# A change to a kernel

A Trainium2 kernel in Tile. Each change is traced through the code before it is run; then its result is given, and at the end why.

## The inputs

From the reference program:

~~~python
D_MODEL = 2048
BATCH = 1
SEQ = 512
DEPTH = 1
DEC_BATCH = 8
DEC_SEQ = 4
PAST_LEN = 4096
PAGE_SIZE = 128
MIX_WIDTH = D_MODEL
ATTN_WIDTH = MIX_WIDTH // 2
POOL_WIDTH = MIX_WIDTH - ATTN_WIDTH
HEAD_DIM = 64
N_HEADS_A = ATTN_WIDTH // HEAD_DIM
DILATED_CONFIGS = ((128, 1), (512, 4), (2048, 16))
MAX_WINDOW = max(w for w, _ in DILATED_CONFIGS)
BLOCK = 128
POOL_WINDOWS = (2, 4, 8, 16)
N_POOL_GROUPS = len(POOL_WINDOWS)
POOL_GROUP_DIM = POOL_WIDTH // N_POOL_GROUPS
POOL_STATE = max(POOL_WINDOWS) - 1
NUM_BUCKETS = 32
MAX_DISTANCE = MAX_WINDOW
D_FF = -(-8 * D_MODEL // (3 * 256)) * 256
IN_COLS = 3 * ATTN_WIDTH + POOL_WIDTH
EPS = 1e-6
kernel_name = "hymba_dilated_pool_decoder_step"
_drawn_inputs = setup_inputs
def setup_inputs(seed: int = 0) -> dict:
    key = jax.random.key(seed)
    ks = jax.random.split(key, 16)
    win_cache = min(MAX_WINDOW, PAST_LEN)
    nrm = jax.random.normal
    f32 = jnp.float32
    return {
        "x_prompt": nrm(ks[0], (BATCH, SEQ, D_MODEL), f32),
        "x_sample": nrm(ks[1], (DEC_BATCH, DEC_SEQ, D_MODEL), f32),
        "cache_k": nrm(ks[2], (DEPTH, DEC_BATCH, win_cache, N_HEADS_A, HEAD_DIM), f32),
        "cache_v": nrm(ks[3], (DEPTH, DEC_BATCH, win_cache, N_HEADS_A, HEAD_DIM), f32),
        "state_pool": nrm(ks[4], (DEPTH, DEC_BATCH, POOL_STATE, POOL_WIDTH), f32),
        "rel_bias": 0.5 * nrm(ks[5], (NUM_BUCKETS, N_HEADS_A), f32),
        "norm_mix": 1.0 + 0.05 * nrm(ks[6], (DEPTH, D_MODEL), f32),
        "w_in": nrm(ks[7], (DEPTH, D_MODEL, IN_COLS), f32) * D_MODEL ** -0.5,
        "w_pool": nrm(ks[8], (DEPTH, N_POOL_GROUPS, POOL_GROUP_DIM, POOL_GROUP_DIM), f32) * POOL_GROUP_DIM ** -0.5,
        "pool_scale": 1.0 + 0.05 * nrm(ks[9], (DEPTH, POOL_WIDTH), f32),
        "w_out": nrm(ks[10], (DEPTH, MIX_WIDTH, D_MODEL), f32) * MIX_WIDTH ** -0.5,
        "norm_ffn": 1.0 + 0.05 * nrm(ks[11], (DEPTH, D_MODEL), f32),
        "w_gate": nrm(ks[12], (DEPTH, D_MODEL, D_FF), f32) * D_MODEL ** -0.5,
        "w_up": nrm(ks[13], (DEPTH, D_MODEL, D_FF), f32) * D_MODEL ** -0.5,
        "w_down": nrm(ks[14], (DEPTH, D_FF, D_MODEL), f32) * D_FF ** -0.5,
        "norm_final": 1.0 + 0.05 * nrm(ks[15], (D_MODEL,), f32),
    }
def setup_inputs(seed=0):
    import zlib
    import numpy as np
    out = dict(_drawn_inputs(seed))
    spreads = {}
    factors = {}
    for name, (base, spread) in spreads.items():
        noise = np.random.default_rng([zlib.crc32(name.encode()), seed]).standard_normal(out[name].shape)
        drawn = base * np.exp(spread * noise) if base else spread * noise
        out[name] = __import__('jax').numpy.asarray(drawn.astype(out[name].dtype))
    for name, factor in factors.items():
        out[name] = (out[name] * factor).astype(out[name].dtype)
    return out
~~~

## The kernel

This version passes the check below. Parts that the changes do not touch are left out, as marked.

~~~python
import math
from collections import deque
from contextlib import ExitStack
import numpy as np
import concourse.bass as bass
import concourse.tile as tile
from concourse import mybir
F32 = mybir.dt.float32
F32R = mybir.dt.float32r
AF = mybir.ActivationFunctionType
ALU = mybir.AluOpType
AX = mybir.AxisListType
PSUM = bass.MemoryType.PSUM
DRAM = bass.MemoryType.DRAM
P = 128
DM = 2048
KT = DM // P
SEQ = 512
DB, DT = 8, 4
NS = DB * DT
TOK = SEQ + NS
HALF = TOK // 2
H, DH = 16, 64
FF = 5632
NFF = FF // P
NB = 32
WC = 2048
EPS = 1e-6
NEG = -1.0e30
CONFIGS = ((128, 1), (512, 4), (2048, 16))
POOL_W = (2, 4, 8, 16)
PST = 15
KEYS = [i for i in range(WC - 512) if i % 16 < DT] + list(range(WC - 512, WC))
NK = len(KEYS)
NJ = NK // P
NL = NK + NS
HL = NL // 2
NK1 = HL - NS
PIECE = 2048
U_ORDER = [6, 7, 4, 5, 2, 3, 0, 1]
CHUNK = 12
F_ORDER = list(range(12)) + list(range(22, 34)) + list(range(12, 21)) + list(range(34, 37)) + [21] + list(range(37, 44))
def bucket(d):
    if d < NB // 2:
        return max(d, 0)
    v = np.log(np.float32(d) / np.float32(NB // 2)) / np.float32(math.log(WC / (NB // 2))) * np.float32(NB // 2)
    return min(NB // 2 + int(v), NB - 1)
def mult(d):
    return sum(1 for w, s in CONFIGS if 0 <= d <= w and d % s == 0)
def split12(x):
    m, e = np.frexp(np.float64(x))
    hi = np.ldexp(np.round(m * 4096) / 4096, e)
    return np.float32(hi), np.float32(np.float64(x) - hi)
def constants():
    c = {}
# ... lines 56 to 94 left out
    c["ident"] = np.eye(P, dtype=np.float32)
    return c
class Stream:
    def __init__(self, nc, pool, units, width, ahead_dma, ahead_prep, held):
        self.nc, self.pool, self.units, self.width = nc, pool, units, width
        self.ahead_dma, self.ahead_prep, self.held = ahead_dma, ahead_prep, held
        self.nd = self.nh = self.np = self.nu = 0
        self.lead = 1
        self.raw, self.parts = {}, {}
    def load(self, upto):
        while self.nd < min(len(self.units), upto):
            ap = self.units[self.nd]
            t = self.pool.tile([P, self.width, P], F32, tag="raw", name="raw", bufs=self.ahead_dma)
            self.nc.sync.dma_start(t[:, :ap.shape[1]], ap)
            self.raw[self.nd] = (t, ap.shape[1])
            self.nd += 1
    def prep(self, upto):
        nc = self.nc
        bufs = self.ahead_prep + self.held + 1
        upto = min(len(self.units), upto)
        while self.np < upto:
            while self.nh < min(len(self.units), self.np + 1 + self.lead):
                self.load(self.nh + 1)
                t, n = self.raw.pop(self.nh)
                hi = self.pool.tile([P, self.width, P], F32R, tag="whi", name="whi", bufs=bufs)
                nc.scalar.activation(hi[:, :n], t[:, :n], AF.Copy)
                self.parts[self.nh] = (t, hi, n)
                self.nh += 1
            t, hi, n = self.parts[self.np]
            lo = self.pool.tile([P, self.width, P], F32R, tag="wlo", name="wlo", bufs=bufs - 1)
            nc.vector.tensor_sub(lo[:, :n], t[:, :n], hi[:, :n].bitcast(F32))
            self.parts[self.np] = (hi, lo, n)
            self.np += 1
    def next(self):
        self.prep(self.nu + 1 + self.ahead_prep)
        self.load(self.np + self.ahead_dma)
        return self.take()
    def take(self):
        r = self.parts.pop(self.nu)
        self.nu += 1
        return r
def program(ctx, tc, a):
    nc = tc.nc
    ctx.enter_context(tc.manual_schedule())
    def pool(name, side="left", **k):
        return tc.tile_pool(name=name, bufs=1, side=side, **k)
    cst = ctx.enter_context(pool("cst"))
    dr = ctx.enter_context(tc.tile_pool(name="dr", bufs=1, space=DRAM))
    pacc = ctx.enter_context(tc.tile_pool(name="pacc", bufs=1, space=PSUM))
    dma = nc.sync.dma_start
    gains = cst.tile([P, 3, KT], F32, name="gains")
    nc.scalar.dma_start(gains, a["gains"])
    ident = cst.tile([P, P], F32, name="ident")
    nc.scalar.dma_start(ident, a["ident"])
    ones = cst.tile([P, 1], F32, name="ones")
    nc.gpsimd.memset(ones, 1.0 / DM)
    fd = dr.tile([H, 640], F32, name="fd")
    mixd = [dr.tile([P, TOK], F32, name=f"mixd{i}") for i in range(KT)]
    x1d = [dr.tile([P, TOK], F32, name=f"x1d{i}") for i in range(KT)]
    def two(t):
        return t.rearrange("p (a b) -> p a b", a=2)
    def acc_tile():
        return pacc.tile([P, 2, 512], F32, tag="acc", name="acc", bufs=2)
    def mm3(acc, wh, wl, xh, xl, i, kt, start, stop):
        for h in range(2):
            c = slice(h * HALF, (h + 1) * HALF)
            o = acc[:, h, :HALF]
            nc.tensor.matmul(o, wh[:, i, :], xh[:, kt, c], start=start, stop=False)
            nc.tensor.matmul(o, wh[:, i, :], xl[:, kt, c], start=False, stop=False)
            nc.tensor.matmul(o, wl[:, i, :], xh[:, kt, c], start=False, stop=stop)
    eps = cst.tile([P, 1], F32, name="eps")
    nc.gpsimd.memset(eps, EPS)
    first = cst.tile([P, 1], F32, name="first")
    nc.scalar.activation(first, eps, AF.Copy)
    def inv_rms_steps(pool, ssum, banks, out=None):
        n = ssum.shape[1]
        full = n // P
        cols = [k * P for k in range(full)] + ([n - P] if n % P else [])
        m = banks[0][:, :len(cols)]
        for k, c in enumerate(cols):
            nc.tensor.matmul(m[:, k:k + 1], ssum[:, c:c + P], ones[:, :1], start=True, stop=True)
        yield
        v, s, r = (pool.tile([P, len(cols)], F32, name=x, tag=x) for x in ("rv", "rs", "rr"))
        nc.scalar.activation(s, m, AF.Sqrt, bias=eps)
        nc.vector.tensor_scalar(v, m, EPS, None, op0=ALU.add)
        nc.vector.reciprocal(r, s)
        nc.vector.tensor_mul(s, r, r)
        nc.vector.scalar_tensor_tensor(s, s, -0.5, v, op0=ALU.mult, op1=ALU.mult)
        nc.vector.scalar_tensor_tensor(r, s, 1.5, r, op0=ALU.add, op1=ALU.mult)
        yield
        yield
        for k, c in enumerate(cols):
            f = k * P
            w = min(P, n - f)
            o = banks[1][:, f:f + w] if f + w <= 512 else banks[0][:, :w]
            nc.tensor.matmul(o, r[:, k:k + 1].to_broadcast([P, P]), ident[:, f - c:f - c + w], start=True, stop=True)
        yield
        if out is not None:
            nc.vector.tensor_copy(out[:, :512], banks[1])
            nc.vector.tensor_copy(out[:, 512:], banks[0][:, :n - 512])
    def inv_rms(*args):
        for _ in inv_rms_steps(*args):
            pass
    UW = 4
    NU = KT // UW
# ... lines 200 to 218 left out
    hH = hp_.tile([P, KT, TOK], F32R, name="hH")
    hL = hp_.tile([P, KT, TOK], F32R, name="hL")
    rinv = hp_.tile([P, TOK], F32, name="rinv")
    ep = pa.enter_context(pool("ep"))
    psx = ExitStack()
    pS = psx.enter_context(tc.tile_pool(name="pS", bufs=1, space=PSUM))
    qT, kT, vT, spl = {}, {}, {}, {}
    def q_out(hp, acc):
        qT[hp] = ep.tile([P, TOK], F32, name="qT", tag="tA")
        nc.vector.scalar_tensor_tensor(two(qT[hp]), acc[:, :, :HALF], DH ** -0.5, two(rinv), op0=ALU.mult, op1=ALU.mult)
    def k_out(hp, acc):
        kT[hp] = ep.tile([P, TOK], F32, name="kT", tag="tB")
        nc.vector.tensor_mul(two(kT[hp]), acc[:, :, :HALF], two(rinv))
        dma(a["k"][hp], kT[hp])
    def project(acc):
        for u in range(NU):
            wh, wl, _ = ws.next()
            for i in range(UW):
                kt = UW * u + i
                mm3(acc, wh, wl, hH, hL, i, kt, kt == 0, kt == KT - 1)
                yield
    accq, acck = acc_tile(), acc_tile()
    with pool("st", side="right") as sp:
        rb33 = sp.tile([NB + 1, H], F32, name="rb33")
        nc.gpsimd.memset(rb33, 1.0)
        nc.scalar.dma_start(rb33[:NB], a["rel_bias"])
        c33 = sp.tile([NB + 1, 640], F32, name="c33")
        nc.scalar.dma_start(c33, a["c33"])
        f_sb = ep.tile([H, 640], F32, name="f_sb", tag="pm")
        ssum = sp.tile([P, TOK], F32, name="ssum")
        xts = [None] * KT
        def load_x(lo, hi):
            for kt in range(lo, hi):
                xts[kt] = sp.tile([P, TOK], F32, name="xt", tag="xt", bufs=KT)
                dma(xts[kt], a["xT"][kt])
        def norm_step(kt):
            x = xts[kt]
            gcol = gains[:, 0, kt:kt + 1]
            nc.scalar.activation(hH[:, kt, :], x, AF.Copy, scale=gcol)
            nc.vector.scalar_tensor_tensor(hL[:, kt, :], x, gcol, hH[:, kt, :].bitcast(F32), op0=ALU.mult,
                                           op1=ALU.subtract)
        def square_step(kt):
            if kt == 0:
                nc.scalar.activation(ssum, xts[kt], AF.Square)
            else:
                sq = sp.tile([P, TOK], F32, name="sq", tag="sq", bufs=2)
                nc.scalar.activation(sq, xts[kt], AF.Square)
                nc.vector.tensor_add(ssum, ssum, sq)
        load_x(0, 1)
        ws.load(2)
        load_x(1, 4)
        ws.load(4)
        load_x(4, 8)
        ws.lead = 0
        norm_step(0)
        ws.prep(2)
        norm_step(1)
        ws.load(6)
        load_x(8, 12)
        for u in range(NU):
            wq, wk = ws.take(), ws.take()
            for i in range(UW):
# ... lines 281 to 285 left out
                if i >= 2:
                    ws.prep(2 * u + 1 + i)
                    ws.load(2 * u + 5 + i)
                if kt == 3:
                    load_x(12, KT)
                for acc, w in ((accq, wq), (acck, wk)):
                    mm3(acc, w[0], w[1], hH, hL, i, kt, kt == 0, kt == KT - 1)
                if kt == 8:
                    fps = pS.tile([P, 512], F32, tag="S", name="fps")
# ... lines 295 to 302 left out
        accv = pS.tile([P, 2, 512], F32, tag="samp", name="accv")
        racc = [pS.tile([P, 512], F32, tag=t, name="racc") for t in "ST"]
        rms = inv_rms_steps(sp, ssum, racc, rinv)
        for i, _ in enumerate(project(accv)):
            if i < 8:
                square_step(8 + i)
# ... lines 309 to 315 left out
    at = ra.enter_context(pool("at", side="right"))
# ... lines 317 to 323 left out
    NBUF = 3
    loaded = deque()
    state = {"n": 0}
    rb4 = at.tile([P, H], F32, name="rb4")
    delta = at.tile([P, DT], F32, name="delta")
    bohR = at.tile([P, NL], F32R, name="bohR")
    browR = at.tile([16, NL], F32R, name="browR")
    selR = at.tile([16, P], F32R, name="selR")
    vmask = at.tile([P, 4, P], F32, name="vmask")
    sel64 = at.tile([P, 64], F32, name="sel64")
    btH = at.tile([P, 4, P], F32R, name="btH")
    btL = at.tile([P, 4, P], F32R, name="btL")
    qz = [at.tile([P, 2, 160], F32, name=f"qz{i}") for i in range(4)]
    qd = [at.tile([P, 2, 32], F32, name=f"qd{i}") for i in range(4)]
    kn = [at.tile([P, NS], F32, name=f"kn{i}") for i in range(4)]
    vn = [at.tile([P, P], F32, name=f"vn{i}") for i in range(4)]
    pt7 = at.tile([P, P], F32, name="pt7")
    rbH = at.tile([P, H], F32R, name="rbH")
    rbL = at.tile([P, H], F32R, name="rbL")
    kvp = [ra.enter_context(pool("kvp", side="right"))]
    def load_piece():
        n = state["n"]
        if n < len(pieces) and len(loaded) < NBUF:
            src = pieces[n]
            t = kvp[0].tile([P, PIECE], F32, tag="kv", name="kv", bufs=NBUF)
            w = src.shape[1] * src.shape[2]
            v = t[:, :w].rearrange("p (c k) -> p c k", c=src.shape[1])
            dma(v, src)
            loaded.append(v)
            state["n"] = n + 1
    for t in qz + qd + vn + [pt7]:
        nc.gpsimd.memset(t, 0.0)
    def setup_steps():
        for t in range(DT):
            dma(rb4[t * NB:(t + 1) * NB], a["rel_bias"])
        dma(delta, a["delta"])
        stage = kvp[0].tile([P, PIECE], F32, tag="kv", name="kv", bufs=NBUF)
# ... lines 361 to 386 left out
    def v_out(hp, acc):
        vT[hp] = at.tile([P, TOK], F32, name="vT", tag="vT", bufs=2)
        nc.vector.tensor_mul(two(vT[hp]), acc[:, :, :HALF], two(rinv))
        dma(a["v"][hp], vT[hp])
    ths = {}
    def bias_load(hp):
        ths[hp] = []
        for s in range(2):
            t = at.tile([P, SEQ], F32, name="th", tag=f"th{s}")
            dma(t, bass.AP(tensor=fd.tensor, offset=fd.offset + (2 * hp + s) * 640, ap=[[1, P], [1, SEQ]]))
            ths[hp].append(t)
    bias_load(0)
    def spread(hp):
        q, k = qT.pop(hp), kT.pop(hp)
        p = hp % 4
        for hl in range(2):
            r = slice(64 * hl, 64 * hl + 64)
            qs = q[r, SEQ:].rearrange("p (h b t) -> p h b t", h=2, b=4)
            z = qz[p][r].rearrange("p h (b c) -> p h b c", b=4)[:, :, :, 4 * hl:4 * hl + 4]
            nc.vector.tensor_copy(z, qs)
            d = qd[p][r].rearrange("p h (b c) -> p h b c", b=4)[:, :, :, 4 * hl:4 * hl + 4]
            nc.vector.tensor_copy(d, qs)
        nc.vector.tensor_copy(kn[p], k[:, SEQ:])
        spl[hp] = q, k
    def prompt_steps(hp):
        v = vT.pop(hp)
        qk = spl.pop(hp)
        qh, kh, ql, kl = (at.tile([P, SEQ], F32R, name=n, tag=n) for n in ("qh", "kh", "ql", "kl"))
        tiles4 = lambda t: t.rearrange("p (a b) -> p a b", a=4)
# ... lines 416 to 421 left out
        nc.vector.tensor_sub(kl, qk[1][:, :SEQ], kh.bitcast(F32))
        th = ths.pop(hp)
        pt = pS.tile([P, 4, P], F32, tag="S", name="tps")
        for j in range(4):
            nc.tensor.transpose(pt[:, j], v[:, j * P:(j + 1) * P], ident)
        vtok = at.tile([P, 4, P], F32, name="vtok", tag="vtok")
        nc.vector.tensor_copy(vtok, pt)
        yield
        pt = pS.tile([P, 4, P], F32, tag="T", name="tps")
# ... lines 431 to 433 left out
        ptt = [at.tile([P, 3, SEQ], F32, name="ptt", tag=f"ptt{s}") for s in range(2)]
        probs, sms = {}, {}
        def scores(i):
            w = (i + 1) * P
            c = slice(i * P, (i + 1) * P)
            ps = [pS.tile([P, 512], F32, tag=t, name="S") for t in "ST"]
            for k, (q, x) in enumerate(((qh, kh), (qh, kl), (ql, kh))):
                for s in range(2):
                    r = slice(64 * s, 64 * s + 64)
                    nc.tensor.matmul(ps[s][:, :w], q[r, c], x[r, :w], start=(k == 0), stop=(k == 2))
            for s in range(2):
                prob = at.tile([P, SEQ], F32, name="prob", tag="prob", bufs=4)
                sm = at.tile([P, 4], F32, name="sm", tag="sm", bufs=4)
                nc.vector.tensor_tensor_reduce(prob[:, :w], ps[s][:, :w], th[s][:, SEQ - w:], 1.0, NEG, op0=ALU.add,
                                               op1=ALU.max, accum_out=sm[:, 0:1])
                nc.vector.tensor_scalar(sm[:, 1:2], sm[:, 0:1], -1.0, None, op0=ALU.mult)
                nc.scalar.activation(prob[:, :w], prob[:, :w], AF.Exp, bias=sm[:, 1:2], accum_out=sm[:, 2:3])
                probs[2 * i + s], sms[2 * i + s] = prob, sm
        def scaled(n):
            w = (n // 2 + 1) * P
            sm = sms.pop(n)
            nc.vector.reciprocal(sm[:, 3:4], sm[:, 2:3])
            nc.vector.tensor_scalar(probs[n][:, :w], probs[n][:, :w], sm[:, 3:4], None, op0=ALU.mult)
        def turned(n):
            i, s = divmod(n, 2)
            prob = probs.pop(n)
            pt = pS.tile([P, 4, P], F32, tag="ST"[s], name="tps")
            for j in range(i + 1):
                nc.tensor.transpose(pt[:, j], prob[:, j * P:(j + 1) * P], ident)
            m = min(i + 1, 3)
            nc.vector.tensor_copy(ptt[s][:, :m, i * P:(i + 1) * P], pt[:, :m])
            if i == 3:
                nc.scalar.activation(ptt[s][:, 1, :P], pt[:, 3], AF.Copy)
# ... lines 467 to 481 left out
        po = pS.tile([P, 512], F32, tag="S", name="O")
# ... lines 483 to 489 left out
        m = at.tile([P, SEQ], F32, name="mp", tag="mp")
# ... lines 491 to 493 left out
    def sample_steps(g):
        ps = pS.tile([P, 2, 512], F32, tag="samp", name="SS")
# ... lines 496 to 516 left out
        sm = at.tile([P, 4], F32, name="sm", tag="sms", bufs=2)
        prob = at.tile([P, NL], F32, name="sprob", tag="sprob")
# ... lines 519 to 529 left out
        ptr = at.tile([P, NJ, P], F32, name="ptr", tag="ptr")
        for half in range(2):
            pt = pS.tile([P, 4, P], F32, tag="T", name="tps")
# ... lines 533 to 544 left out
        pot = pS.tile([P, 2, 512], F32, tag="samp", name="SO")
# ... lines 546 to 559 left out
        vm = at.tile([P, 4, P], F32, name="vm", tag="vm")
# ... lines 561 to 566 left out
        m = at.tile([P, 64], F32, name="ms", tag="ms")
# ... lines 568 to 572 left out
    PAD = 16
    psc = ep.tile([P, 8], F32, name="psc")
    rcnt = ep.tile([P, 16], F32, name="rcnt")
    sts = {}
    def state_load(ft):
        sts[ft] = ep.tile([P, DB, PST], F32, name="st", tag="st")
        dma(sts[ft], a["state"][:, ft])
    def u_out(ft, acc):
        g, w = ft // 2, POOL_W[ft // 2]
        st = sts.pop(ft)
        u = ep.tile([P, PAD + TOK], F32, name="u", tag="tA")
        nc.gpsimd.memset(u[:, :PAD], 0.0)
        nc.vector.tensor_mul(two(u[:, PAD:]), acc[:, :, :HALF], two(rinv))
        dma(a["pp"][ft], u[:, PAD + SEQ - PST:PAD + SEQ])
        yield
        uc = ep.tile([P, DB, PST + DT], F32, name="uc", tag="uc")
        nc.vector.tensor_copy(uc[:, :, :PST], st)
        nc.vector.tensor_copy(uc[:, :, PST:], u[:, PAD + SEQ:].rearrange("p (b t) -> p b t", b=DB))
        n = u_order.index(ft) + 1
        if n < len(u_order):
            state_load(u_order[n])
        dma(a["sp"][ft], uc[:, :, DT:])
        yield
        z = ep.tile([P, TOK], F32, name="z", tag="tB")
        cur, sh, lvl = u, 1, 0
        while sh < w:
            lo = PAD - (w - 2 * sh)
            nxt = ep.tile([P, PAD + SEQ], F32, name="ps", tag=f"ps{lvl % 2}")
# ... lines 601 to 609 left out
        while sh < w:
            lo = PST - (w - 2 * sh)
            nxt = ep.tile([P, DB, PST + DT], F32, name="ss", tag=f"ss{lvl % 2}")
# ... lines 613 to 617 left out
        if ft % 2 == 0:
            zH[g] = ep.tile([P, 2, TOK], F32R, name="zH", tag="zH")
            zL[g] = ep.tile([P, 2, TOK], F32R, name="zL", tag="zL")
# ... lines 621 to 623 left out
    def pool_load(g):
        wpp[g] = ep.tile([P, 2, 256], F32, name="wpr", tag="wpr")
        dma(wpp[g], a["w_pool"][:, g])
    def pool_weights(g):
        raw = wpp[g]
        wH = ep.tile([P, 2, 256], F32R, name="wpH", tag="wpH")
        wL = ep.tile([P, 2, 256], F32R, name="wpL", tag="wpL")
        nc.scalar.activation(wH, raw, AF.Copy)
        nc.vector.tensor_sub(wL, raw, wH.bitcast(F32))
        wpp[g] = (wH, wL)
    def pool_out(g, psum, done):
        wH, wL = wpp.pop(g)
        for _ in range(2):
            yield
        for n in range(2):
            m = ep.tile([P, TOK], F32, name="pm", tag="pm")
            for h in range(2):
                o = psum[0].tile([P, 512], F32, tag="ST"[h] if psum[1] == 1 else "T", name="pout", bufs=psum[1])[:, :HALF]
# ... lines 642 to 650 left out
                yield
    def run(gen, n=10 ** 6):
        r = 0
        for _ in range(n):
            r = next(gen, -1)
            if r == -1:
                return -1
        return r or 0
    def finish(queue):
        while queue:
            run(queue.pop())
    SPAN = 3 * KT
    S_FROM, S_TO = 2 * SPAN, 28 * KT
    S_STEPS, P_STEPS = 4 * 16, 36
# ... lines 665 to 668 left out
    def tick(lo, hi):
        clock["d"] += 1
        d = clock["d"]
        if d < S_FROM and d % 3 == 0:
            run(setup, 1)
        if d == S_FROM:
            run(setup)
        while prompt and clock["p"] < (d - lo) * P_STEPS / (hi - lo):
            clock["p"] += 1
            if run(prompt[0], 1) < 0:
                prompt.pop()
        while samples and clock["s"] < (d - S_FROM) * S_STEPS / (S_TO - S_FROM):
            r = run(samples[0], 1)
            if r < 0:
                samples.popleft()
            elif r == 0:
                break
            clock["s"] += 1
    for hp in range(8):
        for out in (q_out, k_out, v_out):
            acc = accv
            if hp:
                acc = acc_tile()
                for _ in project(acc):
                    tick(SPAN * hp, SPAN * hp + SPAN - 2)
            if hp or out is v_out:
                out(hp, acc)
        finish(prompt)
        clock["p"] = 0
        spread(hp)
        prompt.append(prompt_steps(hp))
        if hp % 2:
            samples.append(sample_steps(hp // 2))
    pool_load(u_order[0] // 2)
    state_load(u_order[0])
    dma(psc, a["pool_scale"])
    dma(rcnt, a["rcnt"])
    def to_dram(kt, m):
        dma(mixd[kt], m)
    def mix_in(kt, t):
        nc.scalar.activation(mH[:, kt], t, AF.Copy)
        nc.vector.tensor_sub(mL[:, kt], t, mH[:, kt].bitcast(F32))
    staged = deque()
    def mix_load():
        if mixes:
            kt = mixes.popleft()
            t = mx.tile([P, TOK], F32, name="mst", tag="mt", bufs=5)
            dma(t, mixd[kt])
            staged.append((kt, t))
    pb = ExitStack()
    ctx_b = ctx.enter_context(ExitStack())
    mixes = deque()
    pools = deque()
    pp = [pS, 1]
    for n, ft in enumerate(u_order):
        if n == 6:
            finish(prompt)
            while samples:
                run(samples.popleft())
            ra.close()
            psx.close()
            mx = ctx_b.enter_context(pool("mx", side="right"))
            mp = pb.enter_context(pool("mp", side="right"))
            mH = mp.tile([P, KT, TOK], F32R, name="mH")
            mL = mp.tile([P, KT, TOK], F32R, name="mL")
            pp[:] = [pb.enter_context(tc.tile_pool(name="pw", bufs=1, space=PSUM)), 2]
            mixes.extend(list(range(8)) + [8 + f for f in u_order[:4]])
            for _ in range(4):
                mix_load()
        acc = acc_tile()
        for i, _ in enumerate(project(acc)):
            tick(8 * SPAN, 8 * SPAN + 3 * KT)
            if pools and run(pools[0], 1) < 0:
                pools.popleft()
            if staged and i % 2 and (n > 6 or i > 5):
                mix_in(*staged.popleft())
                mix_load()
        if n % 2 == 0:
            pool_weights(ft // 2)
        elif n < 7:
            pool_load(u_order[n + 1] // 2)
        pools.append(u_out(ft, acc))
        run(pools[0], 1)
        if n % 2:
            pools.append(pool_out(ft // 2, pp, to_dram if n < 4 else mix_in))
    m_order = list(range(8)) + [8 + f for f in u_order]
    HK = KT // 2
    B11, B21, T2, T1, T3, T4 = range(6)
    bH = bL = None
    HF = NFF // 2
    class Winograd:
        P1, P2, P6, P5, P7, P4, P3 = range(7)
        ORDER = (P2, P6, P5, P7, P1, P4, P3)
        def __init__(self, pairs, raw, ops, sums, out):
            self.pairs, self.raw, self.ops, self.sums, self.out = pairs, raw, ops, sums, out
            seq = [(0, self.P1)]
            for i in range(len(pairs)):
                for p in self.ORDER:
                    seq.append((i + 1, p) if p == self.P1 else (i, p))
            self.seq = [x for x in seq if x[0] < len(pairs)]
            self.np = self.nh = self.nl = 0
            self.q, self.s, self.parts, self.bank, self.cp = {}, {}, {}, {}, {}
            self.later = deque()
        def load(self, upto):
            while self.nl < min(upto, len(self.pairs)):
                i = self.nl
                for what in ("a11", "a12", "s1", "s3", "a22"):
                    for u in range(2):
                        self.load_unit(i, what, u)
                self.nl += 1
        def load_unit(self, i, what, u):
            if (i, what, u) in self.q:
                return
            pool, tag, bufs = self.raw[{(0, "a12"): "a11", (1, "a11"): "a12"}.get((i, what), what)]
            t = pool.tile([P, UW, P], F32, name=what, tag=tag, bufs=bufs)
            w, n0, n1 = self.pairs[i]
            def part(r, c):
                k = (HK if c == 2 else 0) + UW * u
                return w[n1 if r == 2 else n0][:, k:k + UW, :]
            terms = {"a11": ((1, 1),), "a12": ((1, 2),), "a22": ((2, 2),), "s1": ((2, 1), (2, 2)),
                     "s3": ((2, 1), (1, 1))}[what]
            dma(t, part(*terms[0]))
            for x in terms[1:]:
                nc.gpsimd.dma_start(t, part(*x), accum_op=ALU.add)
            self.q[i, what, u] = t
        def prep(self, upto):
            upto = min(upto, 2 * len(self.seq))
            while self.np < upto:
                while self.nh < min(2 * len(self.seq), self.np + 2) and self.ready(self.nh):
                    self.high()
                x, hi = self.parts[self.np]
                lo = wpa.tile([P, UW, P], F32R, tag="wlo", name="wlo", bufs=4)
                nc.vector.tensor_sub(lo, x, hi.bitcast(F32))
                self.parts[self.np] = (hi, lo)
                self.np += 1
        def ready(self, n):
            (i, p), u = self.seq[n // 2], n % 2
            return p in (self.P1, self.P2) or i < self.nl
        def high(self):
            if True:
                (i, p), u = self.seq[self.nh // 2], self.nh % 2
                r = lambda what: self.q[i, what, u]
                new = lambda tag: self.sums.tile([P, UW, P], F32, name=tag, tag=tag, bufs=2)
                if p == self.P1:
                    x = r("a11")
                elif p == self.P2:
                    x = r("a12")
                elif p == self.P6:
                    x = self.s[i, u] = new("s2")
                    nc.vector.tensor_add(x, r("s1"), self.q.pop((i, "a11", u)))
                elif p == self.P5:
                    x = self.q.pop((i, "s1", u))
                elif p == self.P7:
                    x = self.q.pop((i, "s3", u))
                elif p == self.P4:
                    x = self.q.pop((i, "a22", u))
                else:
                    x = new("s4")
                    nc.vector.tensor_add(x, self.q.pop((i, "a12", u)), self.s.pop((i, u)))
                hi = wpa.tile([P, UW, P], F32R, tag="whi", name="whi", bufs=5)
                nc.scalar.activation(hi, x, AF.Copy)
                self.parts[self.nh] = (x, hi)
                self.nh += 1
        def run(self, between=None):
            for n, (i, p) in enumerate(self.seq):
                if p == self.P1:
                    self.load(i + 2)
                name = {self.P2: "Y", self.P5: "Z", self.P3: "Z"}.get(p, "X")
                start = p in (self.P1, self.P2, self.P5)
                if start:
                    self.bank[i, name] = pC.tile([P, 512], F32, name=name, tag=name, bufs=2 if name == "X" else 1)
                o = self.bank[i, name][:, :HALF]
                bh, bl = self.ops(p)
                for u in range(2):
                    self.prep(2 * n + u + 3)
                    ahead = self.nh - 1
                    if self.later and self.seq[ahead // 2][1] not in (self.P6, self.P7, self.P3):
                        self.later.popleft()()
                    wh, wl = self.parts.pop(2 * n + u)
                    for j in range(UW):
                        k = UW * u + j
                        first, last = start and k == 0, k == HK - 1
                        nc.tensor.matmul(o, wh[:, j], bh[:, k], start=first, stop=False, skip_group_check=True)
                        nc.tensor.matmul(o, wh[:, j], bl[:, k], start=False, stop=False, skip_group_check=True)
                        nc.tensor.matmul(o, wl[:, j], bh[:, k], start=False, stop=last, skip_group_check=True)
                if between:
                    between(n)
                self.out(self, i, p, o)
    fc = ExitStack()
    pC = None
    gd = [dr.tile([P, 2, TOK], F32, name=f"gd{i}") for i in range(HF)]
    pairs = [(a[w], p, p + HF) for p in range(HF) for w in ("w_gate", "w_up")]
    raws = {"a11": (wpa, "raw", 4)}
    ops = {}
    cur = {}
    def ff_out(wn, i, p, o):
        if p == wn.P1:
            cur[i] = (fp if i % 4 == 0 else mx).tile([P, 2, TOK], F32, name="gu", tag="h" if i % 2 == 0 else "t")
        r = cur[i]
        c = lambda x, y: r[:, x, y * HALF:(y + 1) * HALF]
        if p in (wn.P1, wn.P6, wn.P7):
            t = fp.tile([P, HALF], F32, name="cp", tag=f"cp{p}")
            nc.scalar.activation(t, o, AF.Copy)
            wn.cp[i, p] = t
        if p == wn.P2:
            nc.vector.tensor_add(c(0, 0), o, wn.cp.pop((i, wn.P1)))
        elif p == wn.P7:
            nc.vector.scalar_tensor_tensor(c(1, 1), wn.bank[i, "Z"][:, :HALF], -1.0, wn.cp.pop((i, wn.P7)),
                                           op0=ALU.mult, op1=ALU.subtract)
        elif p == wn.P4:
            nc.scalar.activation(c(1, 0), o, AF.Copy, scale=-1.0)
        elif p == wn.P3:
            nc.vector.tensor_add(c(0, 1), o, wn.cp.pop((i, wn.P6)))
            for n in range(2):
                wn.later.append(lambda n=n: nc.vector.tensor_mul(r[:, n], r[:, n], rinv2))
            if i % 2 == 0:
                wn.later.append(lambda: nc.scalar.activation(r, r, AF.Silu))
            else:
                g = cur.pop(i - 1)
                del cur[i]
                for n in range(2):
                    wn.later.append(lambda n=n: nc.vector.tensor_mul(g[:, n], g[:, n], r[:, n]))
                wn.later.append(lambda: dma(gd[i // 2], g))
    xs = {}
    nts = [nt for i in range(HK) for nt in (i, i + HK)]
    def load_x2(n):
        if n < KT:
            xs[n] = mx.tile([P, TOK], F32, name="xr", tag="mt", bufs=5)
            dma(xs[n], a["xT"][nts[n]])
    later = deque()
    def flush(n=10 ** 6):
        while later and n:
            later.popleft()()
            n -= 1
    wn = Winograd(pairs, raws, lambda p: ops[p], None, ff_out)
    load_x2(0)
    for n, nt in enumerate(nts):
        load_x2(n + 1)
        acc = acc_tile()
        for u in range(NU):
            wh, wl, _ = ws.next()
            flush(3)
            if n == KT - 1 and u == 0:
                for w in ("a11", "a12"):
                    wn.load_unit(0, w, 0)
                    wn.load_unit(0, w, 1)
            if n == KT - 1 and u == NU - 1:
                wn.prep(2)
            for i in range(UW):
                j = UW * u + i
                if pools and run(pools[0], 1) < 0:
                    pools.popleft()
                mm3(acc, wh, wl, mH, mL, i, m_order[j], j == 0, j == KT - 1)
        if bH is None:
            assert not pools
            pa.close()
            bp = ctx_b.enter_context(pool("bp"))
            bH = [bp.tile([P, HK, HALF], F32R, name=f"bH{i}", tag=f"bH{i}") for i in range(6)]
            bL = [bp.tile([P, HK, HALF], F32R, name=f"bL{i}", tag=f"bL{i}") for i in range(6)]
            rinv2 = bp.tile([P, TOK], F32, name="rinv2")
            ssum2 = bp.tile([P, TOK], F32, name="ssum2")
        if n == KT - 1:
            wn.prep(3)
        x1 = mx.tile([P, TOK], F32, name="x1", tag="mt", bufs=5)
        nc.vector.tensor_add(two(x1), acc[:, :, :HALF], two(xs.pop(n)))
        dma(x1d[nt], x1)
        if n % 2 == 0:
            h = mx.tile([P, 2, TOK], F32, name="h", tag="h")
        later.append(lambda n=n, nt=nt, h=h, x1=x1:
                     nc.scalar.activation(h[:, n % 2], x1, AF.Copy, scale=gains[:, 1, nt:nt + 1]))
        def square(n=n, x1=x1):
            if n == 0:
                nc.scalar.activation(ssum2, x1, AF.Square)
            else:
                sq = mx.tile([P, TOK], F32, name="sq2", tag="mt", bufs=5)
                nc.scalar.activation(sq, x1, AF.Square)
                later.append(lambda: nc.vector.tensor_add(ssum2, ssum2, sq))
        later.append(square)
        if n % 2:
            t = mx.tile([P, 4, HALF], F32, name="t", tag="t")
            q = lambda i, j, h=h: h[:, i, j * HALF:(j + 1) * HALF]
            subs = [(q(0, 0), 1.0, q(0, 1)), (q(1, 1), -1.0, t[:, 0]), (q(1, 1), 1.0, q(0, 1)), (q(1, 0), -1.0, t[:, 1])]
            xs6 = [q(0, 0), q(1, 0), t[:, 1], t[:, 0], t[:, 2], t[:, 3]]
            k = n // 2
            high = lambda b, k=k, x=xs6: nc.scalar.activation(bH[b][:, k], x[b], AF.Copy)
            low = lambda b, k=k, x=xs6: nc.vector.tensor_sub(bL[b][:, k], x[b], bH[b][:, k].bitcast(F32))
            sub = lambda i, s=subs, t=t: nc.vector.scalar_tensor_tensor(t[:, i], *s[i], op0=ALU.mult, op1=ALU.subtract)
            todo = [(high, B11), (high, B21), (sub, 0), (sub, 1), (low, B11), (low, B21), (high, T2), (high, T1),
                    (low, T2), (low, T1), (sub, 2), (sub, 3), (high, T3), (high, T4), (low, T3), (low, T4)]
            later.extend([lambda f=f, x=x: f(x) for f, x in todo])
    flush(8)
    wn.prep(4)
    flush(3)
    pb.close()
    fp = fc.enter_context(pool("fp", side="right"))
    pC = fc.enter_context(tc.tile_pool(name="pC", bufs=1, space=PSUM))
    for w in ("a12", "s1", "s3", "a22"):
        raws[w] = (fp, w, 4)
    wn.sums = fp
    wn.load(1)
    b22H = fp.tile([P, HK, HALF], F32R, name="b22H")
    b22L = fp.tile([P, HK, HALF], F32R, name="b22L")
    for p, n in ((wn.P1, B11), (wn.P2, B21), (wn.P6, T2), (wn.P5, T1), (wn.P7, T3), (wn.P4, T4)):
        ops[p] = (bH[n], bL[n])
    ops[wn.P3] = (b22H, b22L)
    b22 = {}
    rms = deque()
    def between(n):
        if n in (1, 2):
            flush(5)
        if n == 3:
            racc = acc_tile()
            rms.append(inv_rms_steps(fp, ssum2, (racc[:, 0], racc[:, 1]), rinv2))
        if rms and run(rms[0], 1) < 0:
            rms.popleft()
        if 1 <= n < 5:
            for k in (2 * n - 2, 2 * n - 1):
                b22[k] = mx.tile([P, HALF], F32, name="b22", tag="mt", bufs=5)
                dma(b22[k], x1d[HK + k][:, HALF:])
        if 3 <= n < 7:
            for k in (2 * n - 6, 2 * n - 5):
                gcol = gains[:, 1, HK + k:HK + k + 1]
                nc.scalar.activation(b22H[:, k], b22[k], AF.Copy, scale=gcol)
                nc.vector.scalar_tensor_tensor(b22L[:, k], b22[k], gcol, b22H[:, k].bitcast(F32), op0=ALU.mult,
                                               op1=ALU.subtract)
    ws2 = Stream(nc, wpa, [a["w_down"][nt][:, k:k + UW, :] for c, n in chunks[:-1] for nt in range(KT)
                           for k in range(c, c + n, UW)], UW, 4, 2, 2)
    parts = {}
    def load_g(ci):
        c0, n = chunks[ci]
        groups, staged = [], deque()
        parts[ci] = groups
        def split():
            f, t, (gH, gL) = staged.popleft()
            nc.scalar.activation(gH[:, f], t, AF.Copy)
            return lambda: nc.vector.tensor_sub(gL[:, f], t, gH[:, f].bitcast(F32))
        low = None
        for f in range(n):
            if f % UW == 0:
                b = 3 * (ci % 2) + f // UW
                groups.append(tuple(bp.tile([P, UW, TOK], F32R, name=f"g{x}{b}", tag=f"b{x}{b}") for x in "HL"))
            t = mx.tile([P, TOK], F32, name="gst", tag="mt", bufs=5)
            ff = F_ORDER[c0 + f]
            dma(t, gd[ff % HF][:, ff // HF])
            staged.append((f % UW, t, groups[-1]))
            if low:
                low()
                low = None
            if len(staged) > 2:
                low = split()
            yield
        while low or staged:
            if low:
                low()
            low = split() if staged else None
            yield
    g0 = load_g(0)
    N1 = len(wn.seq)
    def between1(n):
        between(n)
        if n == N1 - 2:
            ws2.load(4)
        if n >= N1 - 8:
            run(g0, 1)
    wn.run(between1)
    ws2.prep(2)
    fc.close()
    fq = ctx.enter_context(pool("fq", side="right"))
    pac2 = ctx.enter_context(tc.tile_pool(name="pac2", bufs=1, space=PSUM))
    x2 = fq.tile([P, KT, TOK], F32, name="x2")
    ssum3 = fq.tile([P, TOK], F32, name="ssum3")
    flip = [0]
    def acc4():
        flip[0] ^= 1
        if flip[0]:
            return pac2.tile([P, 2, 512], F32, tag="acc2", name="acc2", bufs=2)
        return acc_tile()
    lastw, lastr = {}, {}
    def last_load(nt):
        if nt < KT:
            lastr[nt] = wpa.tile([P, UW, P], F32, tag="raw", name="raw", bufs=4)
            dma(lastr[nt], a["w_down"][nt][:, chunks[-1][0]:, :])
    def last_high(nt):
        if nt < KT:
            if nt % 4 == 0:
                b = (1, 2, 4, 5)[nt // 4]
                lastw[nt // 4] = [bp.tile([P, 17, P], F32R, name=f"w{x}{b}", tag=f"b{x}{b}") for x in "HL"]
            nc.scalar.activation(lastw[nt // 4][0][:, nt % 4 * UW:(nt % 4 + 1) * UW], lastr[nt], AF.Copy)
    def last_low(nt):
        if nt < KT:
            h, l = (x[:, nt % 4 * UW:(nt % 4 + 1) * UW] for x in lastw[nt // 4])
            nc.vector.tensor_sub(l, lastr.pop(nt), h.bitcast(F32))
    for ci, (c0, n) in enumerate(chunks[:-1]):
        groups = parts.pop(ci)
        ahead = load_g(ci + 1)
        for nt in range(KT):
            if ci == 0:
                dma(x2[:, nt], x1d[nt])
            acc = acc4()
            for u in range(n // UW):
                if ci == nt == 0:
                    run(g0, 10 ** 6 if u == n // UW - 1 else 2)
                wh, wl, _ = ws2.next()
                gH, gL = groups[u]
                for i in range(UW):
                    k = UW * u + i
                    mm3(acc, wh, wl, gH, gL, i, i, k == 0, k == n - 1)
            if nt > 0:
                run(ahead, 1)
            if ci == 0 and wn.later:
                wn.later.popleft()()
            nc.vector.tensor_add(two(x2[:, nt]), acc[:, :, :HALF], two(x2[:, nt]))
            if ci == len(chunks) - 2 and nt >= KT - 3:
                last_load(nt - KT + 3)
                if nt == KT - 1:
                    last_high(0)
                    last_high(1)
                    last_low(0)
    (gH, gL), = parts.pop(len(chunks) - 1)
    todo, squares = deque(), deque()
    def scaled(rinv3, h, nt, n):
        o = x2[:, nt:nt + n, h * HALF:(h + 1) * HALF]
        nc.vector.tensor_mul(o, o, rinv3[:, None, :].to_broadcast([P, n, HALF]))
        dma(a["y"][nt:nt + n, :, h * HALF:(h + 1) * HALF].rearrange("n p c -> p n c"), o)
    for h in range(2):
        c = slice(h * HALF, (h + 1) * HALF)
        for nt in range(KT):
            if h == 0:
                last_load(nt + 3)
                last_high(nt + 2)
                last_low(nt + 1)
            o = acc4()[:, 0, :HALF]
            wh, wl = lastw[nt // 4]
            for i in range(UW):
                j = nt % 4 * UW + i
                nc.tensor.matmul(o, wh[:, j], gH[:, i, c], start=(i == 0), stop=False)
                nc.tensor.matmul(o, wh[:, j], gL[:, i, c], start=False, stop=False)
                nc.tensor.matmul(o, wl[:, j], gH[:, i, c], start=False, stop=(i == UW - 1))
            x = x2[:, nt, c]
            nc.vector.tensor_add(x, o, x)
            if squares:
                nc.vector.tensor_add(*squares.popleft())
            if nt == 0:
                nc.scalar.activation(ssum3[:, c], x, AF.Square)
            else:
                sq = fq.tile([P, HALF], F32, name="sq3", tag="sq3", bufs=2)
                nc.scalar.activation(sq, x, AF.Square)
                squares.append((ssum3[:, c], ssum3[:, c], sq))
            nc.scalar.activation(x, x, AF.Copy, scale=gains[:, 2, nt:nt + 1])
            if todo and nt > 1:
                todo.popleft()()
        racc = acc_tile()
# ... lines 1121 to 1126 left out
def kernel(**inputs):
# ... lines 1128 to 1131 left out
    def tiles(w):
        k, n = w.shape
        return con(w.reshape(k // P, P, n // P, P).transpose(2, 1, 0, 3))
    x = np.concatenate([i["x_prompt"][0], i["x_sample"].reshape(NS, DM)], 0)
    ins = constants()
# ... lines 1137 to 1156 left out
    a = {n: nc.dram_tensor(n, v.shape, mybir.dt.from_np(v.dtype), kind="ExternalInput").ap() for n, v in ins.items()}
    for n, s in outs.items():
        a[n] = nc.dram_tensor(n, s, F32, kind="ExternalOutput").ap()
# ... lines 1160 to 1166 left out
    sp = res["sp"].reshape(8 * P, DB, PST).transpose(1, 2, 0)
    return (con(y[:SEQ])[None], con(y[SEQ:]).reshape(DB, DT, DM),
            con(k[:SEQ]).reshape(1, 1, SEQ, H, DH), con(v[:SEQ]).reshape(1, 1, SEQ, H, DH), con(pp)[None, None],
            con(k[SEQ:]).reshape(1, DB, DT, H, DH), con(v[SEQ:]).reshape(1, DB, DT, H, DH), con(sp)[None])
~~~

## The check

Each version is built for the chip and then run in the instruction-level simulator with its race detector on. The run must end, and the outputs must be finite and agree with the reference within bounds. A version can fail by a data race, a semaphore race, a deadlock, NaN or inf, wrong values, a read of memory that it has not written, or a refusal by the build. The simulator fills memory that was never written with NaN and refuses most reads of bytes that still belong to an earlier tile. Tile gives a tile its slot at its first write; tiles of one tag take their slots in the order in which the code first writes them, while other ready work may be reordered; a deadlock over slots is found when the kernel is built.

## Change 1, to the kernel above

~~~diff
--- before.py
+++ after.py
@@ -761,11 +761,11 @@
         ORDER = (P2, P6, P5, P7, P1, P4, P3)
         def __init__(self, pairs, raw, ops, sums, out):
             self.pairs, self.raw, self.ops, self.sums, self.out = pairs, raw, ops, sums, out
-            seq = [(0, self.P1)]
+            seq = [(0, self.P1), (0, self.P2), (1, self.P1), (1, self.P2)]
             for i in range(len(pairs)):
                 for p in self.ORDER:
                     seq.append((i + 1, p) if p == self.P1 else (i, p))
-            self.seq = [x for x in seq if x[0] < len(pairs)]
+            self.seq = [x for n, x in enumerate(seq) if x[0] < len(pairs) and x not in seq[:n]]
             self.np = self.nh = self.nl = 0
             self.q, self.s, self.parts, self.bank, self.cp = {}, {}, {}, {}, {}
             self.later = deque()
@@ -788,8 +788,9 @@
             terms = {"a11": ((1, 1),), "a12": ((1, 2),), "a22": ((2, 2),), "s1": ((2, 1), (2, 2)),
                      "s3": ((2, 1), (1, 1))}[what]
             dma(t, part(*terms[0]))
-            for x in terms[1:]:
-                nc.gpsimd.dma_start(t, part(*x), accum_op=ALU.add)
+            if i:
+                for x in terms[1:]:
+                    nc.gpsimd.dma_start(t, part(*x), accum_op=ALU.add)
             self.q[i, what, u] = t
         def prep(self, upto):
             upto = min(upto, 2 * len(self.seq))
@@ -803,7 +804,8 @@
                 self.np += 1
         def ready(self, n):
             (i, p), u = self.seq[n // 2], n % 2
-            return p in (self.P1, self.P2) or i < self.nl
+            needs = {self.P1: "a11", self.P2: "a12", self.P6: "a22"}
+            return p not in needs or (i, needs[p], u) in self.q
         def high(self):
             if True:
                 (i, p), u = self.seq[self.nh // 2], self.nh % 2
@@ -815,7 +817,12 @@
                     x = r("a12")
                 elif p == self.P6:
                     x = self.s[i, u] = new("s2")
-                    nc.vector.tensor_add(x, r("s1"), self.q.pop((i, "a11", u)))
+                    if i == 0:
+                        nc.vector.tensor_add(r("s1"), r("s1"), r("a22"))
+                    nc.vector.tensor_add(x, r("s1"), r("a11"))
+                    if i == 0:
+                        nc.vector.tensor_add(r("s3"), r("s3"), r("a11"))
+                    del self.q[i, "a11", u]
                 elif p == self.P5:
                     x = self.q.pop((i, "s1", u))
                 elif p == self.P7:
@@ -831,8 +838,10 @@
                 self.nh += 1
         def run(self, between=None):
             for n, (i, p) in enumerate(self.seq):
-                if p == self.P1:
+                if p == self.P1 and i != 1:
                     self.load(i + 2)
+                if (i, p) == (0, self.P4):
+                    self.load(3)
                 name = {self.P2: "Y", self.P5: "Z", self.P3: "Z"}.get(p, "X")
                 start = p in (self.P1, self.P2, self.P5)
                 if start:
@@ -965,6 +974,9 @@
     for w in ("a12", "s1", "s3", "a22"):
         raws[w] = (fp, w, 4)
     wn.sums = fp
+    for w in ("a11", "a12"):
+        for u in range(2):
+            wn.load_unit(1, w, u)
     wn.load(1)
     b22H = fp.tile([P, HK, HALF], F32R, name="b22H")
     b22L = fp.tile([P, HK, HALF], F32R, name="b22L")
@@ -1029,7 +1041,7 @@
         if n == N1 - 2:
             ws2.load(4)
         if n >= N1 - 8:
-            run(g0, 1)
+            run(g0, 2)
     wn.run(between1)
     ws2.prep(2)
     fc.close()
~~~

### Trace

1. The hunks in order.
 - `__init__`: `seq` begins (0,P1),(0,P2),(1,P1),(1,P2), and repeats are dropped. This moves the uses of PSUM tags X, Y, Z, the `cp` tags and the `gu` tiles.
 - `load_unit`: for i=0 the accumulating DMAs into `s1` and `s3` go.
 - `ready`: it tests `q` for a11, a12 or a22.
 - `high`, P6: for i=0, two VectorE adds into `s1` and `s3`; a11 is dropped by `del`.
 - `run`: (1,P1) loads nothing; (0,P4) calls `load(3)`.
 - Before `wn.load(1)`: `load_unit(1, a11/a12, u)` into the fp tag "a12".
 - `between1`: two steps of `g0` in place of one.

2. The new order by hand: n=0 (0,P1), 1 (0,P2), 2 (1,P1), 3 (1,P2), 4 (0,P6), 5 (0,P5), 6 (0,P7), 7 (0,P4), 8 (0,P3), 9 (1,P6), 10 (1,P5), 11 (1,P7), 12 (2,P1), 13 (1,P4), 14 (1,P3). In the old order n=9 is also (1,P6), so only positions 2 to 8 are permuted. With 44 pairs there are 308 entries either way, and each product appears once.

3. PSUM: do two pairs open at once collide? X has `bufs=2`: X(0) lives over n=0..7 and X(1) over 2..13. X(2) at n=12 takes X(0)'s slot, last read by the P4 activation at n=7. Y has one slot: Y(1) at n=3 waits for the `tensor_add` of (0,P2), emitted at n=1. Z(0) runs n=5..8 and Z(1) starts at 10. Each tile has its own bank, and the Trainium skill (PSUM) states that a first matmul clears bits only in its own 2 KiB bank, so P1(1) cannot clear the sum that P6(0) continues. The order is sound here.

4. Tiles of `ff_out`. `cp0`: P1(0) written at n=0, consumed at n=1; P1(1) written at n=2, consumed at n=3. `cp` of P6(0): n=4 to n=8, before P6(1) at 9. `cur[1]` is the mx tile of tag "t", now first written at n=3. Are all readers of the earlier `t` out by then? After n=KT-1, `later` holds 18 items: the older ones fit into four `flush(3)` calls. The square adds one more, and `flush(8)` and `flush(3)` leave 8: low T1, two subs, two highs, two lows, one add. `between(1)` takes five and `between(2)` three, so none is left at n=3.

5. Operands of the products. T2, T1, T3 and T4 are emitted by `between(2)` and needed from n=4. `b22H` is written in between 3..6 and read by P3 at n=8, one position later than before. `rinv2`: the generator runs at n=3..7, and its copies come at 7. The first multiply by it is appended at n=8. (The printed `inv_rms_steps` has four yields, so five runs end it.)

6. `ready` and `prep` at the start. `wn.prep(2)` wants units 0 to 2, `prep(3)` unit 3: (0,a11) and (0,a12) are in `q`. `prep(4)` offers unit 4, (1,P1), but (1,a11,0) is not in `q`, so the loop stops at `nh`=4 with `np`=4 and no missing part. At n=1, u=0, `prep(5)` makes units 4 and 5, loaded by then. Unit 8, P6(0), is made at n=2, u=1; a22(0) came with `load(1)`. P5, P7, P4 and P3 need nothing more than what P6's loads brought. Unit 24, (2,P1), is reached near n=10, after `load(3)` at n=7. For later pairs P1(i) loads pair i+1, as in the old run.

7. Values for pair 0. `s1` holds A21, then `r("s1") + r("a22")` gives A21+A22; `s2` adds a11; `s3` becomes A21+a11. These equal the `terms` sums. The adds come before the pops by P5 and P7, on fp32 SBUF operands, legal for VectorE. `a22` stays unchanged for P4. Each add follows its plain DMA through a tracked tile, so data is present; same-engine read-after-write between the s1 add and the s2 add is Tile's dependence to order. No byte is read before it is written.

8. Slots. wpa "raw": a11(0)x2, a12(0)x2, then a11(2). The last reader of a11(0) is now the `s3` add in P6(0), emitted before `load(3)`. fp "a12": a11(1)x2, a12(1)x2, the same order as before. `load_unit(1, ...)` runs after `raws["a12"]` is set, so the name resolves.

9. Could `load(3)` hang? a12(2) u0 takes the slot of a11(1) u0, whose last reader is P6(1), emitted after the load. The sync queue therefore stands until unit 18. Does unit 18 depend on a sync DMA queued behind? It needs s1(1), with its accumulations, and a11(1), all queued at n=0 or earlier. The b22 loads were queued at n=1..4. Units before 18 use pairs 0 and 1 only, so PE, ACT and DVE advance and the slot frees. s1(2), s3(2), a22(2) take slots of pair 0, whose readers do not depend on that queue. No cycle forms.

10. `s2` (two slots): s2(0) is consumed by units 16 and 17, and s2(1) written by units 18 and 19, in that order on VectorE. `whi` holds at most units m..m+3 plus the one before, five slots. `later` gets pair 0's three items at n=8; they leave well before n=14 and in FIFO order, so Silu still precedes the product.

11. The doubled `g0`. Group b uses tags bH0, bH1, bH2 (B11, B21, T2). At the end: (last,P1) is N1-9, P2 N1-6, P6 N1-5. Pace: steps 0,1 at N1-8; 2,3 at N1-7, where `split` of f=0 writes group 0, after the last P1. Step 6 at N1-5 writes group 1 (f=4), after the last P2 matmul at N1-6. Step 10 at N1-3 writes group 2 (f=8), after P6 at N1-5. Each runs in `between`, after that position's matmuls have been emitted. ACT thus waits only on earlier PE work. Sixteen offered steps exceed the 15 available; `next(gen, -1)` handles the exhausted generator, also in the ci=0 loop.

12. Its DMAs: f=0..11 reads gd[0..11], written long before. "mt" has five slots; f=5 takes that of f=0, whose `low` is emitted at step 3. At most four staged tiles are alive, independent of pace.

13. Weighing: no fault was found. The riskiest new access is the early write of group 1 over B21's slot; the position of the last P2, one trip before step 6, closes it. Next is the a12(2) load standing on the sync queue, closed by step 9. The forecast is that the version builds and passes.

Verdict before the run: it passes the check (chance of passing: 86 in 100).

### Result

The version passed the check. It also gave the right result on a Trainium2 chip.

## Why change 1 passed

A near version deadlocked:

~~~text
DeadlockException: Deadlock detected!
Tile a12_9052 (needed by I-9053, InstDMACopy from kernel.py::790) is waiting for a slot of tag 'a12' (without tag= or offset=, a tile's tag is its name) of pool 'fp' (bufs=4); all of that tag's slots are held by a11_8937, a11_8939, a12_8941, a12_8943.
If the tiles on a line above must be live at the same time, raise bufs= for their tag or give some of them another tag.
  line 1170, in kernel: with tile.TileContext(nc) as tc, ExitStack() as ctx:
~~~

From that version to this one:

~~~diff
--- before.py
+++ after.py
@@ -839,6 +839,8 @@
         def run(self, between=None):
             for n, (i, p) in enumerate(self.seq):
-                if p == self.P1:
+                if p == self.P1 and i != 1:
                     self.load(i + 2)
+                if (i, p) == (0, self.P4):
+                    self.load(3)
                 name = {self.P2: "Y", self.P5: "Z", self.P3: "Z"}.get(p, "X")
                 start = p in (self.P1, self.P2, self.P5)
~~~

The place where it could most easily have broken is the third pair's load. `(1, "a11")` maps to tag `a12` with four slots, so the two a11 and two a12 tiles of pair 1 fill it. The a12 load of pair 2 needs a slot of a11(1), freed only by the P6(1) add (unit 18, emitted at n=7, u=1). Until then the load stands on the sync queue.

In the near version, (1,P1) at n=2 calls `load(3)`. `between(2)` to `between(4)` then queue `b22[2]` to `b22[7]` behind that load. From `between(4)` on, ScalarE and VectorE wait for those tiles in `b22H` and `b22L`, ahead of the P6(1) add. That closes the cycle. The message names `a12_9052` at the DMA and two a11 and two a12 holders; the path through `b22` is the likely rest, not named.

`if p == self.P1 and i != 1:` and `if (i, p) == (0, self.P4):` move the load to n=7, after all `b22` loads (n=1..4). The stalled queue then holds nothing unit 18 needs. Before the change, (1,P1) stood at n=5, also after them. The rule comes from the code and the message: under `tc.manual_schedule()`, a load waiting for a slot must not stand ahead of a load on the same queue that the slot's release needs. The build found the near fault, so no program reached a chip.

The trace in hindsight. Step 9 decided it: "The b22 loads were queued at n=1..4", ahead of `load(3)` at n=7, and unit 18 uses only data already queued. Step 13 ranked the early `g0` write above this load, although the near version broke at the load. Recounts agree: 308 products, 8 items left in `later`, unit 18 at n=7, 15 steps of `g0` against 16 offered. The pass settles the doubled `g0` pace and the stall on `a12`; the chip run gave the right result. Step 5 used `inv_rms_steps`, which is printed whole.

To carry over. When products are reordered and a load moves with them, find the last reader of the slot the load takes, then check that no DMA queued behind the load on the same queue is needed before that reader.
